# A change to a kernel

A Trainium2 kernel in raw Bass. Each change is traced through the code before it is run; then its result is given, and at the end why.

## The inputs

From the reference program:

~~~python
D_MODEL = 1024
BATCH = 1
SEQ = 512
DEPTH = 1
MIX_WIDTH = D_MODEL
GMLP_WIDTH = MIX_WIDTH // 2
RWKV_WIDTH = MIX_WIDTH - GMLP_WIDTH
HEAD_DIM = 64
GMLP_HEADS = GMLP_WIDTH // HEAD_DIM
RWKV_HEADS = RWKV_WIDTH // HEAD_DIM
CHUNK = 128
DECAY_LORA = 32
ICLR_LORA = 32
GATE_LORA = 96
RWKV_PROJ = 3 * RWKV_WIDTH + DECAY_LORA + ICLR_LORA + GATE_LORA
IN_WIDTH = 2 * GMLP_WIDTH + RWKV_PROJ
N_GROUPS = 4
EXPERTS_PER_GROUP = 8
N_EXPERTS = N_GROUPS * EXPERTS_PER_GROUP
TOP_K = 2
EXPERT_HIDDEN = 512
MOE_BLOCK = 128
RMS_EPS = 1e-6
LN_EPS = 1e-5
GN_EPS = 64e-5
DEPTH_2 = 2
PLE_DIM = 256
N_EVEN = (DEPTH_2 + 1) // 2
N_ODD = DEPTH_2 // 2
SSD_HEADS = 16
SSD_HEAD_DIM = 64
SSD_INNER = SSD_HEADS * SSD_HEAD_DIM
SSD_GROUPS = 2
SSD_HPG = SSD_HEADS // SSD_GROUPS
SSD_STATE = 128
SSD_CONV = 4
SSD_CHUNK = 128
SSD_XBC = SSD_INNER + 2 * SSD_GROUPS * SSD_STATE
SC_DIM = 1024
SC_CONV = 3
MIX_IN = SSD_INNER + SSD_XBC + SSD_HEADS + 3 * SC_DIM
MIX_OUT = SSD_INNER + SC_DIM
def setup_inputs(seed=0):
    out = dict(first_inputs(seed))
    for name, value in second_inputs(seed + 1).items():
        if name != "x":
            out[name + "_2"] = value
    return out
def setup_inputs(seed=0):
    import zlib
    import numpy as np
    out = dict(_drawn_inputs(seed))
    spreads = {}
    factors = {'ada_b': 4.974,
     'norm1_g': 3.462,
     'gmlp_ln_w': 7.621,
     'gmlp_ln_b': 29.05,
     'gmlp_bs': 3.46,
     'rwkv_w2': 6.962,
     'rwkv_a0': 2.727,
     'rwkv_k_k': 26.138,
     'rwkv_k_a': 5.449,
     'rwkv_gn_w': 27.071,
     'rwkv_gn_b': 46.335,
     'norm2_g': 3.524,
     'router_group_b': 8.0,
     'router_expert_b': 22.628,
     'ssd_conv_b_2': 8.0,
     'ssd_d_2': 4.399,
     'ssd_norm_w_2': 29.595,
     'b_qkv_2': 8.0,
     'attn_sinks_2': 8.0,
     'b_o_2': 5.052,
     'b_ple_gate_2': 8.0}
    for name, (base, spread) in spreads.items():
        noise = np.random.default_rng([zlib.crc32(name.encode()), seed]).standard_normal(out[name].shape)
        drawn = base * np.exp(spread * noise) if base else spread * noise
        out[name] = jnp.asarray(drawn.astype(out[name].dtype))
    for name, factor in factors.items():
        out[name] = (out[name] * factor).astype(out[name].dtype)
    return out
~~~

## The kernel

This version passes the check below. Parts that the changes do not touch are left out, as marked.

~~~python
from contextlib import ExitStack
import numpy as np
import concourse.bass as bass
from concourse import mybir
ALU = mybir.AluOpType
ACT = mybir.ActivationFunctionType
AX = mybir.AxisListType
F32 = mybir.dt.float32
I32 = mybir.dt.int32
F32R = mybir.dt.float32r
P = 128
SEQ = 512
D = 1024
KT = D // P
NCH = SEQ // P
HD = 64
LEVELS = 7
RAW = 4
RING = 8
UNIT = 2048
N_EXP = 32
# ... lines 22 to 44 left out
def every(v):
    v = np.asarray(v).reshape(-1)
    return np.broadcast_to(v, (P, v.size))
# ... lines 48 to 55 stand in the diff
    ("final_g", 8, lambda a: chan(a["final_norm_g"])),
] + [(n, -(-(hi - lo) // P), lambda a, lo=lo, hi=hi: chan(a["rwkv_mu"][0][lo:hi])) for n, lo, hi in MU] + [
# ... lines 58 to 82 left out
N_PAR = _n
# ... lines 84 to 88 left out
def gm2(a):
    out = np.zeros((P, 4, 512), np.float32)
    bs = np.asarray(a["gmlp_bs"][0])
    for j in range(4):
# ... lines 93 to 99 stand in the diff
    out = np.empty((N_EXP, 6, P, UNIT), np.float32)
    for n, key in enumerate(("moe_w_gate", "moe_w_up", "moe_w_down")):
        w = np.asarray(a[key][0])
# ... lines 103 to 116 left out
    for name, lo in (("zu", 0), ("r", 1024), ("k", 1536), ("v", 2048)):
# ... lines 118 to 162 left out
PLAN, N_FIRST = dense_plan()
MOE_UNITS = 6 * N_EXP
SPLIT_UNITS = [i for i, p in enumerate(PLAN) if p[0][0] not in ("ada",)]
SPLIT_NO = {i: n for n, i in enumerate(SPLIT_UNITS)}
# ... lines 167 to 172 left out
def aux_plan():
# ... lines 174 to 177 left out
    for c in range(NCH):
# ... lines 179 to 190 left out
                    a += [("mo", c, lv // 2 - 1)]
# ... lines 192 to 198 stand in the diff
    a += [("stt", c, g) for c in range(3) for g in range(2)]
# ... lines 200 to 234 left out
        self.eng, self.sem, self.n = eng, sem, 0
# ... lines 236 to 241 left out
def build(nc, x_t, params, w_dense, p_t, w_moe, out_t, stop=None):
    ctx = ExitStack()
    with ctx:
# ... lines 245 to 249 left out
        sem = Named(nc, ctx)
        ring = sb("ring", RING * UNIT)
        ring_r = nc.alloc_sbuf_tensor_at("ring_r", [P, 4 * UNIT], F32R, offset=SBUF_AT + RAW * UNIT * 4)
        par = sb("par", N_PAR)
        masks = sb("masks", 12 * P)
        reset = sb("reset", SEQ)
        mod = sb("mod", 48)
        gain = sb("gain", 64)
# ... lines 258 to 260 left out
        psD = ctx.enter_context(nc.psum_tensor("psD", [P, 2, 2, 512], F32))
        psA = ctx.enter_context(nc.psum_tensor("psA", [P, 4, 512], F32))
        ident, ones, blk = (masks[:, P * i:P * i + P] for i in range(3))
# ... lines 264 to 267 left out
        def pc(name, j=None, n=1):
            lo, w = PCOL[name]
            return par[:, lo:lo + w] if j is None else par[:, lo + j:lo + j + n]
        def flat(lo, n):
            return arena[:, lo:lo + n]
        def area(lo, tiles):
            return arena[:, lo:lo + tiles * SEQ].rearrange("p (k t) -> p k t", k=tiles)
        X, H, YC = area(0, 8), area(4096, 8), area(8192, 8)
# ... lines 276 to 278 left out
        RF, KF, VF, KKF, AF, CF, EF = (flat(o + 2048 * i, 2048) for i in range(7))
        LO = area(o + 14336, 3)
# ... lines 281 to 286 left out
        small = flat(sp + 4864, 512)
        AR = HF.rearrange("p (j c a t) -> p j c a t", j=4, c=4, a=2)
        def ring_of(u, nk, nco):
            lo = (u % RAW) * UNIT
            return ring[:, lo:lo + nk * nco].rearrange("p (k n) -> p k n", k=nk)
        def bank(name):
            return psA[:, AUX_NO[name] % 4, :]
        def dbank(group):
            return psD[:, GROUP_NO[group] % 2, :, :]
        def ready(eng, name):
            eng.wait_ge(sem("aux_ready"), AUX_NO[name] + 1)
        def freed(name):
            return sem(f"aux_free{AUX_NO[name] % 4}")
        def group_ready(eng, group):
            eng.wait_ge(sem("units_done"), last_unit(("zv",) if group[0] == "zv" else group) + 1)
        def group_freed(group):
            return sem(f"pair_free{GROUP_NO[group] % 2}")
        def loaded(eng, u):
            eng.wait_ge(sem(f"ring_full{u % RAW}"), 16 * (u // RAW + 1))
        def parts_of(u, nk, nco):
            lo = 2 * (SPLIT_NO[u] % 2) * UNIT
# ... lines 308 to 316 left out
        class Ahead:
# ... lines 318 to 323 left out
            def enter(self, group):
                self(last_unit(("zv",) if group[0] == "zv" else group) + 1)
            def leave(self, group):
                self(last_unit(("zv",) if group[0] == "zv" else group) + 2)
        def part_ready(eng, name, k):
            eng.wait_ge(sem("x_lo"), PART_NO[(name, k)] + 1)
        def part_hi_ready(eng, name, k):
# ... lines 331 to 337 stand in the diff
        MROW0, MROW = flat(sp, 2048), small
        H_P = parts(o + 3 * 2048, o + 5 * 2048, 8)
# ... lines 340 to 347 left out
        pair_rows = nc.dram_tensor("pair_rows", (2 * SEQ, D), F32, kind="Internal").ap()
# ... lines 349 to 354 left out
        MB = 8192
# ... lines 356 to 358 left out
        def take_small(n, *shape):
            lo = at[0]
# ... lines 361 to 367 left out
        LG, GD, GE, GV, OHG = (take_small(n, 4, n // 4) for n in (144, 16, 16, 16, 16))
        GM, GP, GS, M1, M2, E2, W1, W2, T4 = (take_small(4, 4, 1) for _ in range(9))
# ... lines 370 to 380 left out
        XO = flat(MB + 8704, 1024)
        SG, HB, HO = (flat(MB + 10752 + 512 * i, 512) for i in range(3))
        XEP = [area_r(MB + 8704 + 1024 * i, 2) for i in range(2)]
# ... lines 384 to 390 stand in the diff
        CUT0 = RAW
        gate_bank, up_bank, y_banks = psD[:, 0, 0, :], psD[:, 0, 1, :], psD[:, 1, :, :]
# ... lines 393 to 415 left out
        def expert_unit(e, j, tile):
# ... lines 417 to 423 stand in the diff
                sp_.wait_ge(sem("m_lo"), E.unit(j) + 1)
                dst, src = expert_unit(slice(e, e + 1), unit, slot_tile(slot))
                sp_.dma_start(dst, src).then_inc(sem(f"m_full{slot}"), 16)
            def body(E):
                sp_.wait_ge(sem("x_in"), 16)
                for j, unit in stage_units(E):
                    load(E, j, E.e if unit < 4 else E.e - 1, unit)
            for e in range(N_EXP):
# ... lines 432 to 448 stand in the diff
                                           bounds_check=SEQ - 1, oob_is_err=False)
        def scatter(pool, e, buf):
            return pool.indirect_dma_start(pair_rows, bass.IndirectOffsetOnAxis(ap=pair_i[:, e:e + 1], axis=0),
# ... lines 452 to 496 left out
        def moe_act(act, step, root, ahead, x_hi):
            for k in range(KT):
                act.wait_ge(sem("x_mixed"), k + 1)
                act.activation(YC[:, k, :], X[:, k, :], ACT.Square).then_inc(sem("sq2"), 1)
            root(small[:, :])
            for k in range(KT):
# ... lines 503 to 514 stand in the diff
                    act.activation(HT[:, m, 512 * h:512 * h + 512], bank(n_), ACT.Copy).then_inc(freed(n_), 1)
                    act.wait_ge(freed(n_), AUX_NO[n_] // 4 + 1)
                act.dma_start(token_rows[P * m:P * m + P, :], HT[:, m, :]).then_inc(sem("rows_out"), 16)
            def m_cut(E, j):
                slot = E.place(j, RAW)
                act.wait_ge(sem(f"m_full{slot}"), 16 * (E.unit(j) // RAW + 1))
                if E.unit(j) >= PARTS:
                    act.wait_ge(sem("m_used"), E.unit(j) + 1 - PARTS)
                act.activation(expert_parts(E.place(j, PARTS))[0], slot_tile(slot), ACT.Copy).then_inc(sem("m_hi"), 1)
# ... lines 524 to 530 left out
                act.wait_ge(sem("m_used"), E.unit(3) + 1)
# ... lines 532 to 541 left out
                act.wait_ge(sem("m_used"), E.unit(1) + 1 if not first else 2)
# ... lines 543 to 554 left out
            act.wait_ge(sem("units_done"), N_FIRST)
# ... lines 556 to 558 left out
            x_copy(Expert(0), 0)
# ... lines 560 to 565 stand in the diff
            for b in range(2):
                act.wait_ge(sem(f"y_stored{b}"), 16 * (N_EXP // 2 + 1))
            n_over = act.value_load(over_i[0:1, 7:8], min_val=0, max_val=MAX_OVER)
            with act.If(n_over > 0):
                with act.Fori(0, MAX_OVER) as b:
                    act.wait_ge(sem("o_xt"), b + 1)
                    act.activation(XO, x_banks, ACT.Copy).then_inc(sem("o_xe"), 1)
                    act.wait_ge(sem("o_gu"), b + 1)
                    act.activation(SG, gate_bank, ACT.Silu).then_inc(sem("o_sg"), 1)
                    act.wait_ge(sem("o_y"), b + 1)
                    act.activation(YS[0], y_banks, ACT.Copy).then_inc(sem("o_ys"), 1)
# ... lines 577 to 590 stand in the diff
        def moe_vector(dve, step, take, inv_sqrt, ahead, x_lo):
# ... lines 592 to 595 left out
            take(("ss", 2), dve.tensor_scalar(small[:, :], bank(("ss", 2)), 1.0 / D, 1e-6, ALU.mult, ALU.add))
# ... lines 597 to 605 left out
            def top(values, top_v, diff, weight, onehot, n):
                step(dve.tensor_reduce(top_v, values, AX.X, ALU.max))
                step(dve.tensor_tensor(diff, values, top_v.to_broadcast([P, 4, n]), ALU.subtract))
                step(dve.scalar_tensor_tensor(weight, diff, 0.0, bc(DESC[:, 0:n], [P, 4, n], 1),
                                              ALU.is_equal, ALU.mult))
# ... lines 611 to 618 stand in the diff
            step(dve.tensor_tensor(TMP, le, bc(OHG, [P, 4, 8, 4], 2), ALU.mult))
            step(dve.tensor_reduce(SEL, TMP, AX.X, ALU.add))
# ... lines 621 to 628 stand in the diff
            step(dve.tensor_tensor(W2, W1, E2, ALU.mult))
# ... lines 630 to 681 left out
            def body(E):
# ... lines 683 to 693 left out
                dve.wait_ge(sem("m_used"), E.unit(5) + 1)
# ... lines 695 to 697 left out
                dve.tensor_tensor(HB, SG, up_bank, ALU.mult).then_inc(sem("h_done"), 1)
# ... lines 699 to 702 left out
            x_rest(Expert(0), 0)
# ... lines 704 to 709 stand in the diff
                with dve.Fori(0, MAX_OVER) as b:
                    dve.wait_ge(sem("o_sg"), b + 1)
                    dve.tensor_tensor(HB, SG, up_bank, ALU.mult).then_inc(sem("o_h"), 1)
# ... lines 713 to 730 stand in the diff
                                             ALU.mult, ALU.mult).then_inc(sem("x_final"), 1)
                if k >= 1:
                    x_lo("x0", k - 1, X0_P, X[:, k - 1, :])
# ... lines 734 to 740 stand in the diff
            rw = pc("router_w").rearrange("p (k e) -> p k e", k=KT)
# ... lines 742 to 769 left out
            def gate_up(bank_, xe, tiles):
                for i, t in enumerate(tiles):
                    w = t.rearrange("p (k n) -> p k n", k=4)
                    for k in range(4):
                        kk_ = 4 * i + k
                        mm = pe.matmul(bank_, xe[:, P * kk_:P * kk_ + P], w[:, k, :], start=(kk_ == 0), stop=(kk_ == 7))
                    yield mm
            def down(tiles):
                for i, t in enumerate(tiles):
                    w = t.rearrange("p (k n) -> p k n", k=2)
                    for h in range(2):
                        for k in range(2):
                            kk_ = 2 * i + k
                            mm = pe.matmul(y_banks[:, h, :], HO[:, P * kk_:P * kk_ + P],
                                           w[:, k, 512 * h:512 * h + 512], start=(kk_ == 0), stop=(kk_ == 3))
                    yield mm
# ... lines 786 to 802 left out
                mm.then_inc(sem("m_used"), 1)
# ... lines 804 to 823 left out
                    mm.then_inc(sem("m_used"), 1)
# ... lines 825 to 851 left out
            with pe.If(n_over > 0):
                with pe.Fori(0, MAX_OVER) as b:
# ... lines 854 to 882 stand in the diff
        DT = [flat(21504 + 512 * i, 512) for i in range(8)]
        SELH = flat(21504, 2048).rearrange("p (h t) -> p h t", h=16)
        GB = [flat(25600 + 512 * i, 512) for i in range(4)]
# ... lines 886 to 931 left out
        def second_act(act, step, root, ahead, x_hi):
# ... lines 933 to 940 left out
            for q in range(12):
# ... lines 942 to 945 left out
                dst = YS2[:, q, :] if q < 8 else BC[:, q - 8, :]
                act.activation(dst, dbank(g)[:, b, :], ACT.Identity, scale=pc("conv_w", 36 + q),
                               bias=pc("conv_b", q)).then_inc(sem("conv_a"), 1)
                act.wait_ge(sem("conv_b"), q + 1)
                act.activation(dst, dst, ACT.Silu).then_inc(sem("xbc_done"), 1)
                if b == 1:
                    ahead.leave(g)
# ... lines 953 to 959 stand in the diff
                act.activation(BTOK[:, c].rearrange("p g n -> p (g n)"), bank(n_)[:, 0:256], ACT.Copy)\
                   .then_inc(freed(n_), 1)
            act.wait_ge(sem("last_in"), 1)
            act.activation(DEE, DEE, ACT.Exp).then_inc(sem("last_exp"), 1)
            act.activation(DEC, DEC, ACT.Exp).then_inc(sem("last_exp"), 1)
# ... lines 965 to 1102 left out
        def second_vector(dve, step, take, inv_sqrt, ahead, x_lo):
# ... lines 1104 to 1129 left out
            for q in range(12):
                g, b = ("xbc", q // 2), q % 2
                dst = YS2[:, q, :] if q < 8 else BC[:, q - 8, :]
# ... lines 1133 to 1150 left out
            dve.wait_ge(sem("dt_exp"), 1)
# ... lines 1152 to 1157 left out
                step(dve.scalar_tensor_tensor(q_, q_, 1.0 / n, s2, ALU.add, ALU.mult))
# ... lines 1159 to 1165 stand in the diff
            step(dve.tensor_copy(SELH[0:16], ident[0:16, 0:16].unsqueeze(2).to_broadcast([16, 16, P])))
# ... lines 1167 to 1415 left out
        def second_tensor(pe, aux, filled, dense, colsum, weights, product, tile_of):
# ... lines 1417 to 1465 left out
            for j in range(8):
# ... lines 1467 to 1472 left out
                for o_ in range(2):
                    h = 2 * j + o_
                    for c in range(4):
                        cs = slice(P * c, P * c + P)
                        dst = out[HD * o_:HD * o_ + HD, cs]
# ... lines 1478 to 1576 left out
        def _(sp_):
            sp_.dma_start(XF, x_t).then_inc(sem("x_in"), 16)
            sp_.dma_start(par[:, :], params).then_inc(sem("par_in"), 16)
            def load(i):
# ... lines 1581 to 1586 left out
                lo = (i % RAW) * UNIT
                sp_.dma_start(ring[:, lo:lo + nk * nco], w_dense[i, :, 0:nk * nco])\
                   .then_inc(sem(f"ring_full{i % RAW}"), 16)
            for i in range(N_FIRST):
                load(i)
                if PLAN[i][0] == ("lora_g",):
                    for n, g in ((1, "lora_wa"), (0, "lora_g")):
                        at = g1_at if n == 0 else g2_at
                        sp_.wait_ge(sem("units_done"), last_unit((g,)) + 1)
# ... lines 1596 to 1605 stand in the diff
        @block.gpsimd
# ... lines 1607 to 1649 left out
        def _(act):
            step = Steps(act, sem("act_step"))
            roots = [0]
            def root(ap):
                roots[0] += 1
                act.wait_ge(sem("root_in"), roots[0])
                act.activation(ap, ap, ACT.Sqrt).then_inc(sem("root_out"), 1)
# ... lines 1657 to 1702 left out
            for name, buf in (("r", R), ("k", K), ("v", V)):
                for h in range(2):
                    ahead.enter((name, h))
                    group_ready(act, (name, h))
                    for b in range(2):
                        j = 2 * h + b
                        act.activation(buf[:, j, :], dbank((name, h))[:, b, :], ACT.Identity,
# ... lines 1710 to 1726 stand in the diff
                act.activation(C[:, j, :], bank(("wl", j)), ACT.Sigmoid, bias=pc("w0", j))\
                   .then_inc(freed(("wl", j)), 1)
            for j in range(4):
                ready(act, ("al", j))
                act.activation(A[:, j, :], bank(("al", j)), ACT.Sigmoid, bias=pc("a0", j))\
                   .then_inc(freed(("al", j)), 1)
            act.wait_ge(sem("kk_raw"), 1)
            act.activation(EF, KKF, ACT.Square).then_inc(sem("kk_sq"), 1)
            for j in range(4):
# ... lines 1736 to 1750 stand in the diff
                    if c > 0:
                        ready(act, ("st", c - 1))
                    act.activation(buf, bank((nm, c)), ACT.Copy).then_inc(freed((nm, c)), 1)
                for lv in range(LEVELS):
                    for q in range(2):
                        ready(act, ("u", c, lv, q))
                        act.activation(UI[:, 512 * q:512 * q + 512], bank(("u", c, lv, q)), ACT.Copy)\
                           .then_inc(freed(("u", c, lv, q)), 1)
# ... lines 1759 to 1764 left out
                act.activation(UU, bank(("u0", c)), ACT.Copy).then_inc(freed(("u0", c)), 1)
                ready(act, ("sa", c))
                act.activation(SAS, bank(("sa", c)), ACT.Copy).then_inc(freed(("sa", c)), 1)
                ready(act, ("y", c))
                act.activation(V[:, :, P * c:P * c + P],
                               bank(("y", c)).rearrange("p (j t) -> p j t", j=4), ACT.Copy)\
                   .then_inc(freed(("y", c)), 1)
            for j in range(4):
                act.wait_ge(sem("gn_c"), j + 1)
# ... lines 1774 to 1781 stand in the diff
                x_hi(YC_P[0][:, k, :], YC[:, k, :])
            ahead(N_FIRST - 1)
# ... lines 1784 to 1790 left out
        def _(dve):
            step = Steps(dve, sem("dve_step"))
            asked = [0]
            def inv_sqrt(ins, ap):
                asked[0] += 1
                ins.then_inc(sem("root_in"), 1)
                dve.wait_ge(sem("root_out"), asked[0])
                step(dve.reciprocal(ap, ap))
# ... lines 1799 to 1805 left out
            def take(name, ins):
                ins.then_inc(freed(name), 1)
                dve.wait_ge(freed(name), AUX_NO[name] // 4 + 1)
            def cut(n):
# ... lines 1810 to 1813 left out
                dve.tensor_tensor(lo_, ring_of(u, nk, nco), hi, ALU.subtract).then_inc(sem("w_lo"), 1)
            ahead = Ahead(cut)
            ahead.limit = last_unit(("lora_g",))
            def x_lo(name, k, both, src):
                part_hi_ready(dve, name, k)
# ... lines 1819 to 1825 stand in the diff
            take(("ss", 1), dve.tensor_scalar(small[:, :], bank(("ss", 1)), 1.0 / D, 1e-6, ALU.mult, ALU.add))
            inv_sqrt(dve.nop(), small[:, :])
            for k in range(KT):
                ins = dve.tensor_tensor(H[:, k, :], X[:, k, :], small[:, :], ALU.mult)
            step(ins)
            ready(dve, ("mod",))
            take(("mod",), dve.tensor_tensor(mod[:, 0:16], bank(("mod",))[:, 0:16], pc("ada_b", 0, 16), ALU.add))
# ... lines 1833 to 1852 left out
            for name, buf in (("r", R), ("k", K), ("v", V)):
                for h in range(2):
                    ahead.enter((name, h))
                    for b in range(2):
                        j = 2 * h + b
                        dve.wait_ge(sem("shift_a"), n + 1)
                        ins = dve.scalar_tensor_tensor(
                            buf[:, j, 1:SEQ], dbank((name, h))[:, b, 0:SEQ - 1], pc("mu_r", n),
                            buf[:, j, 1:SEQ], ALU.mult, ALU.add)
                        ins.then_inc(sem("shift_b"), 1)
                        n += 1
# ... lines 1864 to 1880 stand in the diff
            step(ins)
            dve.nop().then_inc(sem("kk_raw"), 1)
            for j in range(4):
                dve.wait_ge(freed(("al", j)), AUX_NO[("al", j)] // 4 + 1)
# ... lines 1885 to 1915 left out
            step(dve.tensor_tensor(cum, cum, half.unsqueeze(2).to_broadcast([P, 16, P]), ALU.subtract))
# ... lines 1917 to 1923 stand in the diff
            def cv(t, j):
                return t[:, j, :].rearrange("p (c t) -> p c t", c=4)
# ... lines 1926 to 1936 stand in the diff
            dve.wait_ge(sem("bk"), 8)
            dve.wait_ge(sem("ar"), 8)
            for c in range(4):
                n_ = ("gm", c)
                ready(dve, n_)
                bs = G2[:, 0, :].rearrange("p (j t) -> p j t", j=4)
# ... lines 1943 to 1949 stand in the diff
                        pass
# ... lines 1951 to 1969 left out
                for lv in range(LEVELS):
# ... lines 1971 to 1993 left out
                    if lv in (2, 4):
                        n_ = ("mo", c, lv // 2 - 1)
                        ready(dve, n_)
                        lo = 16 + 8 * c + 4 * (lv // 2 - 1)
# ... lines 1998 to 2027 left out
            for j in range(4):
                inverse(counts_[j], NB[:, j, :])
                step(dve.tensor_tensor(E[:, j, :], E[:, j, :], NB[:, j, :], ALU.mult))
                step(dve.tensor_scalar(E[:, j, :], E[:, j, :], pc("gn_w", j), pc("gn_b", j), ALU.mult, ALU.add))
                step(dve.tensor_tensor(YC[:, 4 + j, :], YC[:, 4 + j, :], E[:, j, :], ALU.add))
            for j in range(4):
# ... lines 2034 to 2040 stand in the diff
                x_lo("yc", k, YC_P, YC[:, k, :])
            for h in range(4):
                ahead.enter(("w_out", h))
                group_ready(dve, ("w_out", h))
                for b in range(2):
                    j = 2 * h + b
                    dve.scalar_tensor_tensor(X[:, j, :], dbank(("w_out", h))[:, b, :], mod[:, 16 + j:17 + j],
                                             X[:, j, :], ALU.mult, ALU.add).then_inc(sem("x_mixed"), 1)
# ... lines 2049 to 2058 left out
        def _(pe):
            done_aux = [0]
            def aux(name):
                n = done_aux[0]
                assert AUX[n] == name, (AUX[n], name)
                done_aux[0] += 1
                if n >= 4:
                    pe.wait_ge(sem(f"aux_free{n % 4}"), n // 4)
                return psA[:, n % 4, :]
            def filled(mm):
                mm.then_inc(sem("aux_ready"), 1)
# ... lines 2070 to 2072 left out
            def product(out, w, x, start, stop_):
# ... lines 2074 to 2077 left out
            def keep_clock(bank_, n):
                for _ in range(n):
                    pe.matmul(bank_, ones, masks[:, 0:SEQ], start=True, stop=True)
            def dense(group, rhs, widths=(P, P), at=None, order=lambda k: k):
                n = GROUP_NO[group]
                if n >= 2:
                    pe.wait_ge(sem(f"pair_free{n % 2}"), n // 2)
                keep_clock(psD[:, n % 2, 0, :], WARM.get(at, 0))
                units = UNITS_OF[group]
                k0, total = 0, sum(nk for _, nk, _ in units)
                for u, nk, nco in units:
                    w = weights(u, nk, nco)
                    offs = [sum(widths[:b]) for b in range(len(widths))]
                    def column(b, k):
                        off, width = offs[b], widths[b]
                        return product(psD[0:width, n % 2, b, :], [v[:, k, off:off + width] for v in w],
                                       rhs(order(k0 + k)), k0 + k == 0, k0 + k == total - 1)
                    if at is not None:
                        for k in range(nk):
                            part_ready(pe, at, order(k0 + k))
                            for b in range(len(widths)):
                                mm = column(b, k)
                    else:
                        for b in range(len(widths)):
                            for k in range(nk):
                                mm = column(b, k)
                    mm.then_inc(sem("units_done"), 1)
                    k0 += nk
            def tile_of(both):
                return lambda k: (both[0][:, k, :], both[1][:, k, :])
            def colsum(name, src, tiles, m=ones, ready_at=None):
                out = aux(name)
                for k in range(tiles):
                    if ready_at is not None:
                        pe.wait_ge(sem(ready_at[0]), ready_at[1](k))
                    mm = pe.matmul(out, m, src(k), start=(k == 0), stop=(k == tiles - 1))
                filled(mm)
# ... lines 2115 to 2150 left out
            hr = tile_of(H_P)
# ... lines 2152 to 2158 stand in the diff
            pe.wait_ge(sem("lora_w"), 1)
# ... lines 2160 to 2166 stand in the diff
            for j in range(4):
# ... lines 2168 to 2270 left out
            pe.wait_ge(sem("lora_g"), 1)
# ... lines 2272 to 2274 left out
            for h in range(4):
# ... lines 2276 to 2282 stand in the diff
STOP = None
def kernel(**inputs):
# ... lines 2285 to 2287 left out
    dense = np.zeros((len(PLAN) + 2, P, UNIT), np.float32)
# ... lines 2289 to 2306 left out
~~~

## The check

Each version is built for the chip and then run in the instruction-level simulator with its race detector on. The run must end, and the outputs must be finite and agree with the reference within bounds. A version can fail by a data race, a semaphore race, a deadlock, NaN or inf, wrong values, a read of memory that it has not written, or a refusal by the build. The simulator fills memory that was never written with NaN and refuses most reads of bytes that still belong to an earlier tile.

## Change 1, to the kernel above

~~~diff
--- before.py
+++ after.py
@@ -48,8 +48,8 @@
 def rows(w, k0, nk, cols):
     w = np.asarray(w)[k0 * P:(k0 + nk) * P][:, cols]
     return w.reshape(nk, P, -1).transpose(1, 0, 2)
-MU = [("mu_r", 0, 512), ("mu_k", 512, 1024), ("mu_v", 1024, 1536), ("mu_xw", 1536, 1568),
-      ("mu_xa", 1568, 1600), ("mu_xg", 1600, 1696)]
+MU = [("mu_r", 0, 512), ("mu_k", 512, 1024), ("mu_v", 1024, 1536), ("mu_xwa", 1536, 1600),
+      ("mu_xg", 1600, 1696)]
 PARAMS = [
     ("c", 8, lambda a: chan(a["c"])), ("ada_b", 48, lambda a: chan(a["ada_b"][0])),
     ("norm1_g", 8, lambda a: chan(a["norm1_g"][0])), ("norm2_g", 8, lambda a: chan(a["norm2_g"][0])),
@@ -93,7 +93,7 @@
         for o in range(2):
             out[64 * o:64 * o + 64, 0, P * j:P * j + P] = bs[2 * j + o]
     out[0:32, 1] = np.asarray(a["rwkv_w2"][0])
-    out[0:32, 2] = np.asarray(a["rwkv_a2"][0])
+    out[32:64, 2] = np.asarray(a["rwkv_a2"][0])
     out[0:96, 3] = np.asarray(a["rwkv_g2"][0])
     return out.reshape(P, UNIT)
 def moe_units(a):
@@ -192,7 +192,7 @@
         a += [("u0", c), ("sa", c), ("y", c)] + ([("st", c)] if c < NCH - 1 else [])
     a += [("gnm", j) for j in range(4)] + [("gnv", j) for j in range(4)] + [("gg", j) for j in range(4)]
     a += [("ss", 2), ("lg",)] + [("ht", m, h) for m in range(4) for h in range(2)] + [("rank",), ("idx",)]
-    a += [("comb", k) for k in range(KT)] + [("ss", 3)]
+    a += [("comb", k) for k in range(4)]
     a += [("da_t",), ("last",)]
     a += [("bct", c) for c in range(4)] + [("xst", c, h) for c in range(4) for h in range(2)]
     a += [("cb", g) for g in range(2)]
@@ -331,7 +331,7 @@
             eng.wait_ge(sem("x_hi"), PART_NO[(name, k)] + 1)
         g1_at, g2_at = ((RAW + 2 * (SPLIT_NO[last_unit((g,))] % 2)) * UNIT for g in ("lora_g", "lora_wa"))
         G1, G2 = ring[:, g1_at:g1_at + UNIT], ring[:, g2_at:g2_at + UNIT].rearrange("p (k n) -> p k n", k=4)
-        LORAS = [(("lora_wa",), 0, 32, 0), (("lora_wa",), 1, 32, 1), (("lora_g",), 0, 96, 2)]
+        LORAS = [(("lora_wa",), 64, 0), (("lora_g",), 96, 2)]
         VTMP = flat(sp + 2816, 2048)
         LM = [CF[:, 0:1024], flat(o + 14336, 1024)]
         UI = CF[:, 1024:2048]
@@ -384,7 +384,10 @@
         XEP = [[v, w] for v, w in zip(XEP, (area_r(MB + 22528 + 1024 * i, 2) for i in range(2)))]
         HTP = [area_r(MB + 11776, 1), area_r(MB + 24576, 1)]
         W3 = area_r(MB + 18432, 8)
+        over_w3 = flat(MB + 18432, 2 * UNIT)
         YS = [flat(MB + 12288 + 1024 * i, 1024) for i in range(2)]
+        def comb_bank(k):
+            return bank(("comb", k)) if k < 4 else psD[:, (k - 4) // 2, (k - 4) % 2, :]
         DIAG = [flat(4096 + P * i, P) for i in range(8)]
         YG = [flat(5120 + 1024 * i, 1024) for i in range(7)] + [flat(MB + 14336, 1024)]
         SQ3 = area(MB + 15360, 8)
@@ -417,7 +420,11 @@
             return tile, w_moe[e, j].rearrange("e p n -> p (e n)")
         def slot_tile(s):
             return ring[:, s * UNIT:(s + 1) * UNIT]
-        def moe_sync(sp_):
+        def over_tile(j):
+            if j % 4 < 2:
+                return slot_tile((N_FIRST + 2 + j % 4) % RAW)
+            return over_w3[:, (j % 4 - 2) * UNIT:(j % 4 - 1) * UNIT]
+        def moe_sync(sp_, load_dense):
             sp_.wait_ge(sem("units_done"), N_FIRST)
             def load(E, j, e, unit):
                 slot = E.place(j, RAW)
@@ -432,17 +439,26 @@
                 body(Expert(e))
             for j, unit in ((2, 4), (3, 5)):
                 load(Expert(N_EXP), j - 2, N_EXP - 1, unit)
-            sp_.wait_ge(sem("m_used"), MOE_UNITS)
             sp_.wait_ge(sem("m_lo"), CUT0 + MOE_UNITS)
+            for i in range(N_FIRST, N_FIRST + 2):
+                load_dense(i)
             sp_.wait_ge(sem("over_ready"), 1)
             n_over = sp_.value_load(over_i[0:1, 7:8], min_val=0, max_val=MAX_OVER)
             with sp_.If(n_over > 0):
+                sp_.wait_ge(sem("m_used"), MOE_UNITS)
                 for b in range(MAX_OVER):
                     ex = sp_.value_load(over_i[0:1, b:b + 1], min_val=0, max_val=N_EXP - 1)
                     for j in range(6):
-                        dst, src = expert_unit(bass.ds(ex, 1), j, slot_tile(j))
+                        if j == 4:
+                            sp_.wait_ge(sem("o_gu"), b + 1)
+                        dst, src = expert_unit(bass.ds(ex, 1), j, over_tile(j))
                         sp_.dma_start(dst, src).then_inc(sem("o_weights"), 16)
                     sp_.wait_ge(sem("o_stored"), (b + 1) * 16)
+            sp_.wait_ge(sem("pairs_out"), 1)
+            for m in range(4):
+                sp_.dma_start(YG[4 + m], pair_rows[P * (4 + m):P * (5 + m), :]).then_inc(sem(f"y_in{m}"), 16)
+            for m in range(4):
+                sp_.wait_ge(sem(f"y_in{m}"), 32)
         def gather(pool, e, buf):
             return pool.indirect_dma_start(buf, None, token_rows,
                                            bass.IndirectOffsetOnAxis(ap=idx[:, e:e + 1], axis=0),
@@ -503,12 +519,12 @@
                 act.wait_ge(sem("xn2"), k + 1)
                 act.activation(H[:, k, :], H[:, k, :], ACT.Identity, bias=mod[:, 24 + k:25 + k])\
                    .then_inc(sem("h2"), 1)
-            act.wait_ge(sem("gd"), 1)
-            act.activation(GE, GD, ACT.Exp).then_inc(sem("ge"), 1)
+            act.wait_ge(sem("logit_diff"), 1)
+            act.activation(GE, GD, ACT.Exp).then_inc(sem("logit_exp"), 1)
             for m in range(4):
                 if m == 2:
-                    act.wait_ge(sem("e2_in"), 1)
-                    act.activation(E2, E2, ACT.Exp).then_inc(sem("e2"), 1)
+                    act.wait_ge(sem("logit_diff"), 2)
+                    act.activation(E2, E2, ACT.Exp).then_inc(sem("logit_exp"), 1)
                 for h in range(2):
                     n_ = ("ht", m, h)
                     ready(act, n_)
@@ -560,6 +576,10 @@
             for e in range(N_EXP):
                 body(Expert(e))
             h_copy(Expert(N_EXP))
+            ahead.limit = len(PLAN)
+            for i in range(2):
+                act.wait_ge(sem("m_used"), MOE_UNITS - 2 + i)
+                ahead(N_FIRST + i)
             act.wait_ge(sem("m_used"), MOE_UNITS)
             act.wait_ge(sem(f"y_stored{(N_EXP - 1) % 2}"), 16 * (N_EXP // 2))
             act.activation(YS[(N_EXP - 1) % 2], y_banks, ACT.Copy).then_inc(sem("y_copied"), 1)
@@ -577,14 +597,17 @@
                     act.wait_ge(sem("o_stored"), (b + 1) * 16)
             act.wait_ge(sem("rows_out"), 16 * 4)
             act.wait_ge(sem("diag"), 1)
-            for n in (0, 4, 1, 5, 2, 6, 3, 7):
-                act.dma_start(YG[n], pair_rows[P * n:P * n + P, :]).then_inc(sem("y_in"), 16)
-            ahead.limit = len(PLAN)
-            ahead(N_FIRST + 1)
-            for k in range(KT):
-                act.wait_ge(sem("x_moe"), k + 1)
-                act.activation(SQ3[:, k, :], X[:, k, :], ACT.Square).then_inc(sem("sq3"), 1)
-            root(small[:, :])
+            act.nop().then_inc(sem("pairs_out"), 1)
+            for m in range(4):
+                act.dma_start(YG[m], pair_rows[P * m:P * m + P, :]).then_inc(sem(f"y_in{m}"), 16)
+            for m in range(4):
+                for k in range(KT):
+                    act.wait_ge(sem("x_moe"), KT * m + k + 1)
+                    act.activation(SQ3[:, k, P * m:P * m + P], X[:, k, P * m:P * m + P], ACT.Square)\
+                       .then_inc(sem("sq3"), 1)
+                if m > 0:
+                    root(small[:, P * (m - 1):P * m])
+            root(small[:, P * 3:P * 4])
             for k in range(KT):
                 act.wait_ge(sem("x_final"), k + 1)
                 x_hi(X0_P[0][:, k, :], X[:, k, :])
@@ -611,8 +634,8 @@
                 step(dve.tensor_reduce(T4, weight, AX.X, ALU.max))
                 step(dve.tensor_tensor(onehot, weight, T4.to_broadcast([P, 4, n]), ALU.is_equal))
             top(LG[:, :, 0:4], GM, GD, GV, OHG, 4)
-            dve.nop().then_inc(sem("gd"), 1)
-            dve.wait_ge(sem("ge"), 1)
+            dve.nop().then_inc(sem("logit_diff"), 1)
+            dve.wait_ge(sem("logit_exp"), 1)
             step(dve.tensor_reduce(GS, GE, AX.X, ALU.add))
             step(dve.reciprocal(GP, GS))
             le = LG[:, :, 4:36].rearrange("p m (g e) -> p m e g", g=4)
@@ -621,8 +644,8 @@
             top(SEL, M1, D1, V8, OH1, 8)
             step(dve.scalar_tensor_tensor(SEL2, OH1, NEG, SEL, ALU.mult, ALU.add))
             top(SEL2, M2, D1, V8, OH2, 8)
-            dve.tensor_tensor(E2, M2, M1, ALU.subtract).then_inc(sem("e2_in"), 1)
-            dve.wait_ge(sem("e2"), 1)
+            dve.tensor_tensor(E2, M2, M1, ALU.subtract).then_inc(sem("logit_diff"), 1)
+            dve.wait_ge(sem("logit_exp"), 2)
             step(dve.tensor_scalar(T4, E2, 1.0, None, ALU.add))
             step(dve.reciprocal(T4, T4))
             step(dve.tensor_tensor(W1, GP, T4, ALU.mult))
@@ -704,6 +727,8 @@
             for e in range(N_EXP):
                 body(Expert(e))
             h_rest(Expert(N_EXP))
+            ahead.limit = len(PLAN)
+            ahead(N_FIRST + 1)
             dve.wait_ge(sem("over_ready"), 1)
             n_over = dve.value_load(over_i[0:1, 7:8], min_val=0, max_val=MAX_OVER)
             with dve.If(n_over > 0):
@@ -713,18 +738,22 @@
                     dve.wait_ge(sem("o_ht"), b + 1)
                     dve.tensor_copy(HO, h_bank).then_inc(sem("o_hte"), 1)
                     dve.wait_ge(sem("o_stored"), (b + 1) * 16)
-            ahead.limit = len(PLAN)
-            ahead(N_FIRST + 1)
-            for k in range(KT):
-                n_ = ("comb", k)
-                ready(dve, n_)
-                dve.scalar_tensor_tensor(X[:, k, :], bank(n_), mod[:, 40 + k:41 + k], X[:, k, :],
-                                         ALU.mult, ALU.add).then_inc(sem("x_moe"), 1)
-                dve.wait_ge(sem("x_moe"), k + 1)
-                dve.nop().then_inc(freed(n_), 1)
-            ready(dve, ("ss", 3))
-            take(("ss", 3), dve.tensor_scalar(small[:, :], bank(("ss", 3)), 1.0 / D, 1e-6, ALU.mult, ALU.add))
-            inv_sqrt(dve.nop(), small[:, :])
+            def mean_root(m):
+                blk_ = slice(P * m, P * m + P)
+                dve.wait_ge(sem("ss3"), m + 1)
+                step(dve.tensor_scalar(small[:, blk_], comb_bank(0)[:, blk_], 1.0 / D, 1e-6, ALU.mult, ALU.add))
+                inv_sqrt(dve.nop(), small[:, blk_])
+            for m in range(4):
+                for k in range(KT):
+                    dve.wait_ge(sem("combined"), KT * m + k + 1)
+                    dve.scalar_tensor_tensor(X[:, k, P * m:P * m + P], comb_bank(k)[:, P * m:P * m + P],
+                                             mod[:, 40 + k:41 + k], X[:, k, P * m:P * m + P],
+                                             ALU.mult, ALU.add).then_inc(sem("x_moe"), 1)
+                if m > 0:
+                    mean_root(m - 1)
+            mean_root(3)
+            for k in range(4):
+                dve.nop().then_inc(freed(("comb", k)), 1)
             for k in range(KT + 1):
                 if k < KT:
                     dve.scalar_tensor_tensor(X[:, k, :], X[:, k, :], pc("final_g", k), small[:, :],
@@ -734,7 +763,7 @@
             if stop == 2:
                 dve.wait_ge(sem("x_final"), KT)
                 dve.nop().then_inc(sem("result"), 1)
-        def moe_tensor(pe, aux, filled, dense, colsum, product):
+        def moe_tensor(pe, aux, filled, dense, colsum, product, keep_clock):
             colsum(("ss", 2), lambda k: YC[:, k, :], KT, ready_at=("sq2", lambda k: k + 1))
             pe.wait_ge(sem("h2"), KT)
             out = aux(("lg",))
@@ -854,29 +883,42 @@
                     pe.wait_ge(sem("o_x"), (b + 1) * 16)
                     x_rows(None, 0, "o_xt")
                     pe.wait_ge(sem("o_xe"), b + 1)
-                    pe.wait_ge(sem("o_weights"), (b + 1) * 96)
-                    for mm in gate_up(gate_bank, XO, [slot_tile(0), slot_tile(1)]):
+                    pe.wait_ge(sem("o_weights"), (b + 1) * 96 - 32)
+                    for mm in gate_up(gate_bank, XO, [over_tile(0), over_tile(1)]):
                         pass
-                    for mm in gate_up(up_bank, XO, [slot_tile(2), slot_tile(3)]):
+                    for mm in gate_up(up_bank, XO, [over_tile(2), over_tile(3)]):
                         pass
                     mm.then_inc(sem("o_gu"), 1)
                     pe.wait_ge(sem("o_h"), b + 1)
                     h_rows("o_ht")
                     pe.wait_ge(sem("o_hte"), b + 1)
-                    for mm in down([slot_tile(4), slot_tile(5)]):
+                    pe.wait_ge(sem("o_weights"), (b + 1) * 96)
+                    for mm in down([over_tile(4), over_tile(5)]):
                         pass
                     mm.then_inc(sem("o_y"), 1)
                     pe.wait_ge(sem("o_stored"), (b + 1) * 16)
             pe.wait_ge(sem("diag"), 1)
-            pe.wait_ge(sem("y_in"), 16 * 8)
-            for k in range(KT):
-                out = aux(("comb", k))
-                for m in range(4):
+            for k in range(4):
+                aux(("comb", k))
+            keep_clock(comb_bank(0), 9)
+            def square_sum(m):
+                blk_ = slice(P * m, P * m + P)
+                for k in range(KT):
+                    pe.wait_ge(sem("sq3"), KT * m + k + 1)
+                    mm = pe.matmul(comb_bank(0)[:, blk_], ones, SQ3[:, k, blk_], start=(k == 0), stop=(k == KT - 1))
+                mm.then_inc(sem("ss3"), 1)
+            for m in range(4):
+                pe.wait_ge(sem(f"y_in{m}"), 32)
+                for k in range(KT):
                     for ch in range(2):
-                        mm = pe.matmul(out[:, P * m:P * m + P], YG[4 * ch + m][:, P * k:P * k + P],
+                        mm = pe.matmul(comb_bank(k)[:, P * m:P * m + P], YG[4 * ch + m][:, P * k:P * k + P],
                                        DIAG[4 * ch + m], start=(ch == 0), stop=(ch == 1))
-                filled(mm)
-            colsum(("ss", 3), lambda k: SQ3[:, k, :], KT, ready_at=("sq3", lambda k: k + 1))
+                    mm.then_inc(sem("combined"), 1)
+                if m > 0:
+                    square_sum(m - 1)
+            square_sum(3)
+            for k in range(4):
+                filled(pe.nop())
         YS2, BC = area(4096, 16), area(12288, 4)
         XDT = flat(14336, 4096).rearrange("p (c n) -> p c n", c=4)
         HIN = [flat(18432 + 1024 * c, 1024) for c in range(3)]
@@ -953,7 +995,7 @@
             ahead.leave(("dt",))
             act.wait_ge(sem("dt_abs"), 1)
             act.activation(DT[2][0:16], DT[1][0:16], ACT.Exp, scale=-1.0).then_inc(sem("dt_exp"), 1)
-            act.activation(gain[0:16, 56:57], pc("a_log")[0:16], ACT.Exp).then_inc(sem("a_exp"), 1)
+            act.activation(gain[0:16, 56:57], pc("a_log")[0:16], ACT.Exp).then_inc(sem("dt_exp"), 1)
             for c in range(4):
                 n_ = ("bct", c)
                 ready(act, n_)
@@ -1159,7 +1201,7 @@
             step(dve.scalar_tensor_tensor(q_, q_, 1.0, s_, ALU.add, ALU.mult))
             step(dve.tensor_scalar(x, x, 0.0, None, ALU.max))
             step(dve.scalar_tensor_tensor(q_, q_, 2.0, x, ALU.mult, ALU.add))
-            dve.wait_ge(sem("a_exp"), 1)
+            dve.wait_ge(sem("dt_exp"), 2)
             da, acs = DT[6][0:16], DT[7][0:16]
             step(dve.tensor_scalar(da, q_, gain[0:16, 56:57], -1.0, ALU.mult, ALU.mult))
             step(dve.tensor_tensor_scan(acs, reset[0:16, :], da, 0.0, ALU.mult, ALU.add))
@@ -1596,10 +1638,10 @@
                         sp_.dma_start(ring[:, at:at + UNIT], w_dense[len(PLAN) + n]).then_inc(sem(f"gm{n + 1}_in"), 16)
             if stop == 1:
                 return finish(sp_)
-            moe_sync(sp_)
+            moe_sync(sp_, load)
             if stop == 2:
                 return finish(sp_)
-            for i in range(N_FIRST, len(PLAN)):
+            for i in range(N_FIRST + 2, len(PLAN)):
                 load(i)
             second_sync(sp_)
             finish(sp_)
@@ -1710,17 +1752,16 @@
                                        scale=gain[:, 8 + n:9 + n]).then_inc(sem("shift_a"), 1)
                         n += 1
                     ahead.leave((name, h))
-            for g, b, w, i in LORAS:
-                if b == 0:
-                    ahead.enter(g)
-                    group_ready(act, g)
-                act.activation(LO[0:w, i, :], dbank(g)[0:w, b, :], ACT.Identity,
+            for g, w, i in LORAS:
+                ahead.enter(g)
+                group_ready(act, g)
+                act.activation(LO[0:w, i, :], dbank(g)[0:w, 0, :], ACT.Identity,
                                scale=gain[0:w, 8 + n:9 + n]).then_inc(sem("shift_a"), 1)
                 n += 1
                 ahead.leave(g)
             act.wait_ge(sem("shift_b"), 13)
             act.activation(LO[0:32, 0, :], LO[0:32, 0, :], ACT.Tanh).then_inc(sem("lora_w"), 1)
-            act.wait_ge(sem("shift_b"), 15)
+            act.wait_ge(sem("shift_b"), 14)
             act.activation(LO[0:96, 2, :], LO[0:96, 2, :], ACT.Sigmoid).then_inc(sem("lora_g"), 1)
             for j in range(4):
                 ready(act, ("wl", j))
@@ -1736,15 +1777,15 @@
                 root(NB[:, j, :])
             act.wait_ge(sem("cum"), 1)
             act.activation(gain[:, 32:48], gain[:, 48:64], ACT.Exp).then_inc(sem("chunk_gain"), 1)
-            for k_, name in ((0, "exp_r"), (1, "exp_a"), (2, "exp_b")):
+            for k_ in range(3):
                 act.wait_ge(sem("cum"), k_ + 1)
                 if k_ == 0:
                     ready(act, ("gm", 3))
-                    act.activation(VTMP, EF, ACT.Exp).then_inc(sem(name), 1)
+                    act.activation(VTMP, EF, ACT.Exp).then_inc(sem("decay_exp"), 1)
                 elif k_ == 1:
-                    act.activation(CF, CF, ACT.Exp).then_inc(sem(name), 1)
+                    act.activation(CF, CF, ACT.Exp).then_inc(sem("decay_exp"), 1)
                 else:
-                    act.activation(EF, EF, ACT.Exp, scale=-1.0).then_inc(sem(name), 1)
+                    act.activation(EF, EF, ACT.Exp, scale=-1.0).then_inc(sem("decay_exp"), 1)
             for c in range(NCH):
                 for nm, buf in (("bt", BTK), ("kt", KTK), ("vt", VTK)):
                     ready(act, (nm, c))
@@ -1774,8 +1815,7 @@
                 act.activation(C[:, j, :], E[:, j, :], ACT.Square).then_inc(sem("gn_sq"), 1)
             for j in range(4):
                 root(NB[:, j, :])
-            act.wait_ge(sem("ya"), 1)
-            act.wait_ge(sem("yb"), 1)
+            act.wait_ge(sem("y_halves"), 2)
             ahead.limit = N_FIRST - 1
             ahead(last_unit(("w_out", 0)))
             for k in range(KT):
@@ -1819,7 +1859,7 @@
                 dve.tensor_tensor(both[1][:, k, :], src, both[0][:, k, :], ALU.subtract).then_inc(sem("x_lo"), 1)
             dve.wait_ge(sem("par_in"), 16)
             lo = PCOL["mu_r"][0]
-            dve.tensor_scalar(gain[:, 8:23], par[:, lo:lo + 15], -1.0, 1.0, ALU.mult, ALU.add)\
+            dve.tensor_scalar(gain[:, 8:22], par[:, lo:lo + 14], -1.0, 1.0, ALU.mult, ALU.add)\
                .then_inc(sem("omm"), 1)
             step(dve.tensor_scalar(gain[:, 24:28], pc("k_a"), -1.0, 1.0, ALU.mult, ALU.add))
             ready(dve, ("ss", 1))
@@ -1864,17 +1904,16 @@
                     dve.wait_ge(sem("shift_b"), n)
                     dve.nop().then_inc(group_freed((name, h)), 1)
                     ahead.leave((name, h))
-            for g, b, w, i in LORAS:
+            for g, w, i in LORAS:
                 ahead.enter(g)
                 dve.wait_ge(sem("shift_a"), n + 1)
-                dve.scalar_tensor_tensor(LO[0:w, i, 1:SEQ], dbank(g)[0:w, b, 0:SEQ - 1],
+                dve.scalar_tensor_tensor(LO[0:w, i, 1:SEQ], dbank(g)[0:w, 0, 0:SEQ - 1],
                                          pc("mu_r", n)[0:w], LO[0:w, i, 1:SEQ], ALU.mult, ALU.add)\
                    .then_inc(sem("shift_b"), 1)
                 n += 1
-                if b == 1 or i == 2:
-                    dve.wait_ge(sem("shift_b"), n)
-                    dve.nop().then_inc(group_freed(g), 1)
-                    ahead.leave(g)
+                dve.wait_ge(sem("shift_b"), n)
+                dve.nop().then_inc(group_freed(g), 1)
+                ahead.leave(g)
             dve.wait_ge(sem("gm2_in"), 16)
             for j in range(4):
                 ins = dve.tensor_scalar(KK[:, j, :], K[:, j, :], pc("k_k", j), None, ALU.mult)
@@ -1917,7 +1956,7 @@
             dve.nop().then_inc(sem("cum"), 1)
             step(dve.tensor_tensor(CF, EF, CF, ALU.subtract))
             dve.nop().then_inc(sem("cum"), 1)
-            dve.wait_ge(sem("exp_r"), 1)
+            dve.wait_ge(sem("decay_exp"), 1)
             dve.nop().then_inc(sem("cum"), 1)
             arr = [AR[:, j, :, 1, :] for j in range(4)]
             ara = [AR[:, j, :, 0, :] for j in range(4)]
@@ -1926,11 +1965,11 @@
             vt = VTMP.rearrange("p (k t) -> p k t", k=4)
             for j in range(4):
                 dve.tensor_tensor(arr[j], cv(R, j), cv(vt, j), ALU.mult).then_inc(sem("ar"), 1)
-            dve.wait_ge(sem("exp_a"), 1)
+            dve.wait_ge(sem("decay_exp"), 2)
             for j in range(4):
                 dve.scalar_tensor_tensor(ara[j], cv(KK, j), -1.0, cv(C, j), ALU.mult, ALU.mult)\
                    .then_inc(sem("ar"), 1)
-            dve.wait_ge(sem("exp_b"), 1)
+            dve.wait_ge(sem("decay_exp"), 3)
             for j in range(4):
                 dve.tensor_tensor(A[:, j, :], A[:, j, :], E[:, j, :], ALU.mult).then_inc(sem("bk"), 1)
                 dve.tensor_tensor(K[:, j, :], K[:, j, :], E[:, j, :], ALU.mult).then_inc(sem("bk"), 1)
@@ -1943,7 +1982,7 @@
                 t1 = T1[:, 0, :].rearrange("p (j t) -> p j t", j=4)
                 take(n_, dve.tensor_tensor(t1, bank(n_).rearrange("p (j t) -> p j t", j=4), bs, ALU.add))
                 step(dve.tensor_tensor(YC[:, 0:4, P * c:P * c + P], YC[:, 0:4, P * c:P * c + P], t1, ALU.mult))
-            dve.nop().then_inc(sem("ya"), 1)
+            dve.nop().then_inc(sem("y_halves"), 1)
             for c in range(NCH):
                 for q in range(4):
                     for nm, buf in (("ab", AB), ("ak", AK)):
@@ -2034,7 +2073,7 @@
                 n_ = ("gg", j)
                 ready(dve, n_)
                 take(n_, dve.tensor_tensor(YC[:, 4 + j, :], YC[:, 4 + j, :], bank(n_), ALU.mult))
-            dve.nop().then_inc(sem("yb"), 1)
+            dve.nop().then_inc(sem("y_halves"), 1)
             ahead.limit = N_FIRST - 1
             ahead(last_unit(("w_out", 0)))
             for k in range(KT):
@@ -2152,7 +2191,7 @@
             for name in ("zu", "r", "k", "v"):
                 for h in range(2):
                     dense((name, h), hr)
-            dense(("lora_wa",), hr, (32, 32))
+            dense(("lora_wa",), hr, (64,))
             dense(("lora_g",), hr, (96,))
             g2, ws = G2, G1[:, 0:1024].rearrange("p (h t) -> p h t", h=8)
             pe.wait_ge(sem("gm2_in"), 16)
@@ -2160,7 +2199,7 @@
             for j in range(4):
                 filled(pe.matmul(aux(("wl", j)), g2[0:32, 1, P * j:P * j + P], LO[0:32, 0, :], start=True, stop=True))
             for j in range(4):
-                filled(pe.matmul(aux(("al", j)), g2[0:32, 2, P * j:P * j + P], LO[0:32, 1, :], start=True, stop=True))
+                filled(pe.matmul(aux(("al", j)), g2[32:64, 2, P * j:P * j + P], LO[32:64, 0, :], start=True, stop=True))
             pe.wait_ge(sem("kk_sq"), 1)
             for j in range(4):
                 filled(pe.matmul(aux(("kn", j)), blk, E[:, j, :], start=True, stop=True))
@@ -2276,7 +2315,7 @@
                 dense(("w_out", h), tile_of(YC_P), at="yc" if h == 0 else None)
             if stop == 1:
                 return
-            moe_tensor(pe, aux, filled, dense, colsum, product)
+            moe_tensor(pe, aux, filled, dense, colsum, product, keep_clock)
             if stop == 2:
                 return
             second_tensor(pe, aux, filled, dense, colsum, weights, product, tile_of)
~~~

### Trace

1. Diff in order.
 - MU merges mu_xw and mu_xa into mu_xwa (64 rows). gm2 puts rwkv_a2 on rows 32:64.
 - AUX plan: eight comb entries plus ("ss", 3) become four comb entries.
 - LORAS: two entries. over_w3 and comb_bank are new; comb_bank 4..7 are the four psD banks.
 - moe_sync: two dense loads move earlier, overflow weights move to over_tile, and half the YG loads move to SP behind pairs_out.
 - Semaphores merge: logit_diff, logit_exp, dt_exp, decay_exp, y_halves.
 - ACT and DVE cut units N_FIRST and N_FIRST+1 before the overflow part.
 - The combine becomes four blocks m of 128 columns, with combined, x_moe, sq3, ss3.
 - gain[:, 8:22]; lora_wa width 64; the al matmul uses rows 32:64.

2. Lora columns. r, k, v take n = 0..11, wa takes 12, g takes 13. That is 14 columns, matching `gain[:, 8:22]` and `par[:, lo:lo + 14]`. shift_b reaches 13 after wa and 14 after g, matching both waits. `LO[32:64, 0, :]` is written by ACT and DVE over 64 rows. Tanh touches rows 0:32 only, and lora_w follows shift_b 13, so the al matmul has its operand. Both matmul operands start at partition 32, a legal row tile. wl j and al j share a bank, but aux waits for wl j's evacuation, so two row tiles do not meet there. Closed.

3. Merged semaphores. decay_exp gets three increments from ACT alone, waited at 1, 2, 3. logit_exp, logit_diff, dt_exp and y_halves likewise have one producer engine, in order. y_in{m} gets 16 from ACT and 16 from SP, and every wait asks for 32, the sum, so no partial count meets it. Names dropped: gd, ge, e2_in, e2, a_exp, exp_r, exp_a, exp_b, ya, yb, y_in (eleven). Names added: logit_diff, logit_exp, decay_exp, y_halves, combined, ss3, pairs_out, y_in0..3 (eleven). The count does not grow.

4. Early dense loads. SP waits m_lo at CUT0 + MOE_UNITS, so every raw slot has been cut before `load_dense(i)`. Does ACT's cut overwrite live expert parts? It waits m_used 190 for i = 0 and 191 for i = 1. m_cut waits `E.unit(j) + 1 - PARTS`; PARTS is in left-out lines. W3 is 8 x 512 = 4096 columns, one pair of parts, so with the two pairs in ring_r a PARTS of 3 fits. Unit 192 then needs 190 and unit 193 needs 191, exactly these waits. Split units before N_FIRST by width: zu 2, zv 2, r/k/v 6, lora 2, w_out 4, sixteen in all, so parity 0 agrees with unit 189's place 0. DVE's lo cut follows the hi cut, as far as the printed lines show.

5. Overflow weights. over_tile 0,1 are the raw slots not taken by the dense loads; 2,3 are over_w3; 4,5 reuse the raw slots after `sp_.wait_ge(sem("o_gu"), b + 1)`. At b = 0 PE waits o_weights 64, and only four DMAs can have been issued by then, so it means all four. It waits 96 before down. W3's last expert reader is covered by m_used MOE_UNITS. SQ3 (MB+15360..19456) overlaps W3, yet ACT writes it after the o_stored waits. No cycle: o_gu needs only j = 0..3.

6. YG loads on SP. `act.nop().then_inc(sem("pairs_out"), 1)` follows ACT's waits on y_stored, rows_out and diag, so SP inherits them. YG[7] ends at MB+15360, where SQ3 begins. Closed.

7. keep_clock writes comb_bank(0) after diag and four aux() calls. Earlier bank users were evacuated before the last down matmuls could run, and the printed aux waits cover named users.

8. Deadlock in the combine? PE does m = 0, m = 1, then square_sum(0) on sq3 8. ACT squares block 0 after x_moe 8, needing only combined 8. DVE runs block 1, then mean_root(0) on ss3 1. ACT runs block 1, then root. At the end: sq3 32, ss3 4, fourth root. It drains.

9. Frees at the end. The dve nops on freed come after ss3 4 and the stepped reciprocal, and ss3 4 implies x_moe 32, so every bank read is done. PE's next psD write also follows sq3 32. The `filled(pe.nop())` increments guard no read. Closed.

10. Bank ordering inside the combine. PE writes `comb_bank(k)[:, P * m:P * m + P]` and DVE reads the same slice after `combined` KT*m + k + 1. What holds PE off bank k at block m+1 until DVE has read block m? For m = 0 to 1, PE waits only y_in1 at 32. At m = 1, k = 0 it writes bank 0, columns 128:256, while DVE's read of bank 0, columns 0:128 (x_moe 1) has been waited for by nobody on PE. The same holds for banks 1 to 7. The old code had aux() and freed here, one bank per k; that wait went with the removed block.

11. Later blocks. square_sum(0) waits sq3 1..8, hence x_moe 8, so block 0's reads are ordered before m = 2. Block 1's reads (x_moe 9..16) are not: m = 2 writes follow square_sum(0) only. square_sum(m-1) also writes bank 0 while DVE may read bank 0 block m.

12. Sharpest case: after `mm.then_inc(sem("ss3"), 1)` DVE runs `dve.tensor_scalar(small[:, blk_], comb_bank(0)[:, blk_], ...)`. PE, with y_in{m+1} already met, goes straight to `comb_bank(0)[:, P * (m+1)...]`. Both start at about the same time in one bank, over all four quadrants. Columns are disjoint, so no byte is shared. The Trainium skill's PSUM page states that TensorE writing and VectorE reading one bank and quadrant at once collide even at disjoint columns, and that ordering must be by bank.

13. Accumulation bits: each start=True clears the bank's bits, but every two-step group in a bank closes before the next opens on PE, and square_sum does likewise. Values would be right without the collision.

14. Weighing. The lora, semaphore, ring and overflow parts close on the printed lines. The combine leaves PE writes and DVE reads of one bank unordered, first at m = 1 against block 0 and most directly at mean_root. The remaining doubt is whether the detector judges PSUM by bank or only by bytes; by bytes everything is ordered. The forecast is a bank conflict.

Verdict before the run: it fails with a data race (chance of passing: 39 in 100).

### Result

The version failed with a data race.

~~~text
PsumBankConflict: PSUM bank conflict (core 0): PE WRITE(psA) and the earlier DVE READ(psA) both use PSUM bank 5, partitions 0-31, and nothing orders them: the earlier instruction is DVE instruction #729 and engine PE is only synchronized with DVE instructions through #726.
Prior Instruction I-6438 : DVE TensorScalarPtr wait:S[combined]>=1 out=[dt.float32@arena_56_set:[[33600, 128], [1, 128]]] in=[dt.float32@psA_set+512:[[2048, 128], [1, 128]], dt.float32@mod_54_set+40:[[48, 128], [1, 1]], dt.float32@arena_56_set:[[33600, 128], [1, 128]]] op0=AluOpType.mult reverse0=False op1=AluOpType.add reverse1=False apply_transpose=False is_tensor_scalar_addr=False is_scalar_tensor_tensor=True is_tensor_tensor_scan=False negate_second_output=False  update:S[x_moe]++1
Current Instruction I-14594 :  PE Matmult wait:S[y_in1]>=32 out=[dt.float32@psA_set+640:[[2048, 128], [1, 128]]] in=[dt.float32@arena_56_set+4224:[[33600, 128], [1, 128]], dt.float32@arena_56_set+6144:[[33600, 128], [1, 128]]] start_tensor_calc=True stop_tensor_calc=False tile_size=(128, 128) tile_position=(0, 0) 
~~~

## Trying a fix

Step 10 found it, and steps 11 and 12 its repeats: PE I-14594 writes psA+640 after only `y_in1`, while DVE #729 (I-6438) reads psA+512 in bank 5. PE must wait for each DVE read of a bank, `mean_root`'s included, so that read counts on `x_moe` too.

~~~diff
--- before.py
+++ after.py
@@ -603,5 +603,5 @@
             for m in range(4):
                 for k in range(KT):
-                    act.wait_ge(sem("x_moe"), KT * m + k + 1)
+                    act.wait_ge(sem("x_moe"), KT * m + max(m - 1, 0) + k + 1)
                     act.activation(SQ3[:, k, P * m:P * m + P], X[:, k, P * m:P * m + P], ACT.Square)\
                        .then_inc(sem("sq3"), 1)
@@ -742,5 +742,7 @@
                 blk_ = slice(P * m, P * m + P)
                 dve.wait_ge(sem("ss3"), m + 1)
-                step(dve.tensor_scalar(small[:, blk_], comb_bank(0)[:, blk_], 1.0 / D, 1e-6, ALU.mult, ALU.add))
+                dve.tensor_scalar(small[:, blk_], comb_bank(0)[:, blk_], 1.0 / D, 1e-6, ALU.mult, ALU.add)\
+                   .then_inc(sem("x_moe"), 1)
+                dve.wait_ge(sem("x_moe"), KT * min(m + 2, 4) + m + 1)
                 inv_sqrt(dve.nop(), small[:, blk_])
             for m in range(4):
@@ -903,4 +905,5 @@
             keep_clock(comb_bank(0), 9)
             def square_sum(m):
+                pe.wait_ge(sem("x_moe"), min((KT + 1) * (m + 1), 4 * KT + 3))
                 blk_ = slice(P * m, P * m + P)
                 for k in range(KT):
@@ -909,4 +912,6 @@
                 mm.then_inc(sem("ss3"), 1)
             for m in range(4):
+                if m > 0:
+                    pe.wait_ge(sem("x_moe"), (KT + 1) * m - 1)
                 pe.wait_ge(sem(f"y_in{m}"), 32)
                 for k in range(KT):
~~~

PE waits `x_moe` 8, 17 and 26 before blocks 1 to 3, and 9, 18, 27 and 35 before the square sums; each count follows the last DVE read of the bank. ACT's thresholds shift for the counted mean reads. DVE reaches every count from PE work already issued, so no cycle appears, and no semaphore is added. The risk left is a fault in the second layer that this conflict hid, or a left-out user of `x_moe`. Chance of passing: 80 in 100.

The patched version passed the check.

The run confirms that the conflict is gone and that neither the shifted `x_moe` counts nor the second layer fails; no hunk was tested alone, and the patched version was not run on a chip. The patch cures the fault but orders more than needed: at 8, 17 and 26 every bank waits for the whole preceding block, and from m = 2 also for a mean read of bank 0 alone. PE's products of one block no longer overlap DVE's reads of the block before.

## Why change 1 failed

The deciding rule is that PSUM accesses by two engines must be ordered by bank and quadrant, not by byte. It is in the message and in the Trainium skill's PSUM page, which reports wrong reads in such collisions, so the fault is one that a run on a chip can meet too (not run).

The passing kernel filled all four m of one bank before `filled(mm)`, and DVE's nop on `freed(n_)` came only after its waited read.

The trace in hindsight. The forecast was right. Step 10 decided it, naming the very pair.

Step 12 leaves open which m it counts where PE "goes straight to `comb_bank(0)[:, P * (m+1)...]`". Counted in PE's loop pass m, which ends with `square_sum(m - 1)`, it is right. Counted in the `mean_root(m)` it races, `square_sum(m)` runs in loop pass m + 1, so for m = 0 and 1 the next products are block m + 2, behind `y_in{m+2}`; for m = 2 the next write is `square_sum(3)`. The hazard it describes remains, and the patched version orders both kinds of write.

Step 4 rested on left-out lines for PARTS, the place of W3 and the sixteen split units; step 7 rested on them for the earlier bank users.

The doubt left in step 14 is settled: the detector judges PSUM by bank.

To carry over. When a loop is reordered so that TensorE returns to a PSUM bank for other columns, check that each write there is ordered with every VectorE or ScalarE access to the same bank and quadrant; disjoint columns do not separate them.
